# Convolution, pooling and attention mixing layer with a routed mixture of experts

A Trainium2 kernel in Tile, and a series of changes to it. Each change is traced through the code, then its result is given.

A static loop over `ORDER` streams dense weight units from HBM through the `raw` tiles, splits those outside `NATIVE` into high and low parts, and runs the convolution, pooling and attention branches, with their matmuls on TensorE and most of their other arithmetic on ScalarE and VectorE. A router then picks experts, and `for e in range(NE)` runs 32 of them: a one-hot gather, two up halves, the activation, the down product and a scatter. Each expert reads 12 weight units from `ring`, whose chunks live in tagged homes that `used(n)` reloads once their last unit has been read. The four PSUM banks `acc` collect the residual, the bias and every expert's output, and a final layer norm stores the result. Waits are generated from the recorded accesses of each tile, and a tile of a one-slot tag waits until the tag's earlier tile has had its last access.

## The inputs

The reference program's inputs, by name, type and shape:

~~~text
x: float32 [1, 256, 1024]
mem: float32 [1, 256, 1024]
mem_ln_g: float32 [1024]
mem_ln_b: float32 [1024]
w_in: float32 [1, 1024, 9216]
b_in: float32 [1, 9216]
conv_a_w: float32 [1, 31, 1024]
conv_a_b: float32 [1, 1024]
ln_a_g: float32 [1, 1024]
ln_a_b: float32 [1, 1024]
w_a_out: float32 [1, 1024, 1024]
b_a_out: float32 [1, 1024]
conv_b_w: float32 [1, 3, 1024]
w_b_out: float32 [1, 1024, 1024]
pool_w: float32 [1, 4, 256, 256]
pool_scale: float32 [1, 1024]
w_mix_out: float32 [1, 1024, 1024]
ln1_g: float32 [1, 1024]
ln1_b: float32 [1, 1024]
w_xq: float32 [1, 1024, 1024]
w_xk: float32 [1, 1024, 1024]
w_xv: float32 [1, 1024, 1024]
w_xo: float32 [1, 1024, 1024]
ln2_g: float32 [1, 1024]
ln2_b: float32 [1, 1024]
router_w: float32 [1, 1024, 32]
router_b: float32 [1, 32]
w_gu: float32 [1, 32, 1024, 2048]
b_gu: float32 [1, 32, 2048]
w_down: float32 [1, 32, 1024, 1024]
b_down: float32 [1, 32, 1024]
ln3_g: float32 [1, 1024]
ln3_b: float32 [1, 1024]
~~~

## The kernel

This version passes the check below. Parts that the changes do not touch are left out, as marked.

~~~python
from contextlib import ExitStack
from collections import deque
import numpy as np
import concourse.bass as bass
import concourse.tile as tile
from concourse import mybir
from concourse.bass import ds
from concourse._compat import with_exitstack
FP = mybir.dt.float32
FR = mybir.dt.float32r
BF = mybir.dt.bfloat16
I32 = mybir.dt.int32
AF = mybir.ActivationFunctionType
OP = mybir.AluOpType
AX = mybir.AxisListType.X
PSUM = bass.MemoryType.PSUM
D = 1024
T = 256
NE = 32
TAPS = 31
CAP = 64
ALPHA = float(2.0 ** 0.25)
EPS = 1e-5
LIMIT = 7.0
SWISH = 1.702
WINS = (2, 4, 8, 16)
PC = {}
# ... lines 28 to 33 left out
NPAR = _n
NPAR1 = PC["router"]
NATIVE_IN = ()
POOL_AFTER = (3, 6)
K_LATE = 0
MEM_H = (1, 2, 4, 5)
TURNS = ((3, (0, 1)), (2, (2, 3)))
AFFINE = 2
# ... lines 42 to 63 left out
ORDER = dense_order()
NU = len(ORDER)
NATIVE = {u for u, (k, a) in enumerate(ORDER) if (k == "xk" and a < 8 - K_LATE) or (k == "xv" and a[1] == 0) or (k == "in" and a in NATIVE_IN)}
UW = 2048
SPLIT = [u for u in range(NU) if u not in NATIVE]
SLOT = {u: i % 3 for i, u in enumerate(SPLIT)}
S3, S2, S1 = (SLOT[u] for u in SPLIT[-3:])
R3, R2, R1 = (f"raw{u % 3}" for u in range(NU - 3, NU))
YS, YN = R1, f"whl{S1}"
NW = NE * 12
FIRST = (("ra0", (0, 1)), ("ra1", (2, 3)), ("rab", (4, 9)), ("re0", (5, 6)), ("re1", (7, 8)), ("C", (10, 11)), ("P", (12, 13)),
         ("raw", (14,)), (f"whl{S3}", (15,)), (f"whl{S2}", (16,)), ("rb", (17,)), ("A", (18, 19)), ("Q", (20, 21)))
WRAP = ("ra0", "ra1", "re0", "re1", "rab", "C", "P", "raw", f"whl{S3}", f"whl{S2}", "rb", "A", "Q")
ONES = ("raw", f"whl{S3}", f"whl{S2}", "rb")
NF = 22
ONES_TO = 120
def later_chunks():
    out, n = [], NF
    while n < NW:
        for h in WRAP:
            if h in ONES and n >= ONES_TO:
                continue
            w = 1 if h in ONES else 2
            if n < NW:
                out.append((h, tuple(range(n, n + w))))
                n += w
    return out
CHUNKS = later_chunks()
assert all(len(c) == 1 or c[0] % 2 == 0 for _, c in CHUNKS)
RE_AT = 106
RE_STEP = 2
EARLY = {u: i for i, u in enumerate(tuple(range(28, 28 + 4 * 10, 4)) + tuple(range(RE_AT, RE_AT + RE_STEP * 8, RE_STEP)))}
RAB_AT = (NU - 11, NU - 10)
C_AT = tuple(range(NU - 8, NU - 4))
P_AT = tuple(range(NU - 4, NU))
SLACK = 4
AHEAD = 3
ASLACK = 0
EARLY_BG = True
OVER_AT, ROWS3_AT = 14, 18
MEM_AT = 8
WARM = (38, 8, 20, 12)
TREE_HOLD = 2
HEAD = ((3, 4), (3, 4), (3, 4), (2, 3))
class Paced:
    def __init__(self, engine, clock, key):
        self._e, self._c, self._k = engine, clock, key
    def __getattr__(self, name):
        f = getattr(self._e, name)
        def call(*args, **kw):
# ... lines 114 to 117 left out
            if self._k == "pe":
# ... lines 119 to 121 left out
                else:
                    t = rate if args[1].dtype == FR else 4 * rate
            elif self._k == "act":
                t = 0.2 + n / 1400.0
            else:
# ... lines 127 to 137 left out
def trunk(ctx, tc, xT, xn, mem, wd, wm, bdn, par, rows, out, upto=None):
    nc = tc.nc
    clock = {"pe": 6.0, "dve": 4.0, "act": 4.0, "step": 0, "hold": 0}
    POOL, SP = nc.gpsimd, nc.sync
    PE, DVE, ACT = (Paced(e, clock, k) for e, k in ((nc.tensor, "pe"), (nc.vector, "dve"), (nc.scalar, "act")))
    ctx.enter_context(tc.manual_schedule())
    perm = ctx.enter_context(tc.tile_pool(name="perm", bufs=1))
    ringA = ctx.enter_context(tc.tile_pool(name="ringA", bufs=1))
    dense = ExitStack()
    early = ExitStack()
    ep = early.enter_context(tc.tile_pool(name="early", bufs=1, side="right"))
    bp = ctx.enter_context(tc.tile_pool(name="big", bufs=1))
    big = {k: None for k in range(9)}
    wp = ctx.enter_context(tc.tile_pool(name="weights", bufs=1))
    dp = dense.enter_context(tc.tile_pool(name="dense", bufs=1))
    pp = dense.enter_context(tc.tile_pool(name="dpsum", bufs=1, space=PSUM))
    def home(tag, shape, dt, name):
        return bp.tile(shape, dt, name=name, tag=tag)
    def hi_lo(tag, name, lead=()):
        t = home(tag, [128, *lead, 8 if not lead else 4, 2, T], FR, name)
        return (t, t[:, :, 0, :], t[:, :, 1, :]) if not lead else t
    raw, whl, whi, wlo = {}, {}, {}, {}
    LOOK = 2
    def load(u):
        raw[u] = wp.tile([128, D], FP, name="raw", tag=f"raw{u % 3}")
        SP.dma_start(out=raw[u], in_=wd[u])
    wpair = wm.rearrange("(n j) p c -> n (j p c)", j=2).rearrange("n (p x) -> n p x", p=128)
    rab = ringA.tile([128, 2, UW], FP, name="rab", tag="rab")
# ... lines 166 to 169 left out
    pooled = [(pools2[:, h, :, 0, :], pools2[:, h, :, 1, :]) for h in range(2)]
    qt = home("Q", [128, 2, UW], FP, "q_t")
    aconv, sa = (qt[:, i].rearrange("p (k t) -> p k t", k=8) for i in range(2))
    x_raw = ep.tile([128, 8, T], FP, name="x_raw", tag="x_raw")
    cprod = ep.tile([128, 8, T], FP, name="cprod")
    pieces = (slice(0, 2), slice(2, 5), slice(5, 8))
    SP.dma_start(out=x_raw[:, pieces[0]], in_=xT[:, pieces[0]])
    load(0)
    SP.dma_start(out=x_raw[:, pieces[1]], in_=xT[:, pieces[1]])
    SP.dma_start(out=x_raw[:, pieces[2]], in_=xT[:, pieces[2]])
    load(1)
    pt = perm.tile([128, NPAR], FP, name="par")
    SP.dma_start(out=pt[:, :NPAR1], in_=par[:, :NPAR1])
    load(2)
    memn = ep.tile([128, 2, D], FP, name="memn", tag="e1")
    def mem_load():
        SP.dma_start(out=memn, in_=mem.rearrange("(c p) d -> p c d", p=128))
    lnp_t = perm.tile([128, 2, 2, 2, 2], FP, name="lnp")
    def lnp(a, k):
        return lnp_t[:, a, k // 4, k % 2, k // 2 % 2:k // 2 % 2 + 1]
    def paired_params(what, i):
        u, j = divmod(i, 2)
        half = slice(64 * u, 64 * u + 64)
        with nc.allow_non_contiguous_dma("a few small vectors"):
            if what == 0:
                b = PC["b_gu"]
                to = pt[half, b:b + 512].rearrange("p (x j y) -> p x j y", j=2, y=4)[:, :, j]
                of = par.rearrange("(r j) c -> j r c", j=2)[j][:, b:b + 512].rearrange("r (x u y) -> r x u y", u=2, y=4)[:, :, u]
                SP.dma_start(out=to, in_=of)
            else:
                for a in range(2):
                    to = lnp_t[half, a, j]
                    of = rows[2 + a].rearrange("(q u f r j) -> u q r f j", q=2, u=2, f=2, r=64, j=2)[u, j]
                    SP.dma_start(out=to, in_=of)
    def pc(name, j, n=1):
        return pt[:, PC[name] + j:PC[name] + j + n]
    jp = dp.tile([128, 128], I32, name="jp", tag="z5")
    POOL.iota(jp, pattern=[[1, 128]], base=0, channel_multiplier=-1)
    ident = perm.tile([128, 128], FP, name="ident")
    DVE.tensor_scalar(ident, jp, 0.0, None, op0=OP.is_equal)
    ones = perm.tile([128, 128], FP, name="ones")
    DVE.memset(ones, 1.0 / D)
    dummy = perm.tile([128, 1], FP, name="dummy")
    eps = perm.tile([128, 1], FP, name="eps")
    DVE.memset(eps, EPS)
    onesb = perm.tile([128, 128], BF, name="onesb")
    DVE.memset(onesb, 1.0)
    below = perm.tile([128, 128], BF, name="below")
    DVE.tensor_scalar(below, jp, 0.0, None, op0=OP.is_gt)
    slots = perm.tile([128, CAP], FP, name="slots")
    POOL.iota(slots, pattern=[[1, CAP]], base=1, channel_multiplier=0, allow_small_or_imprecise_dtypes=True)
    def split(hi, lo, src):
        ACT.activation(hi, src, AF.Copy)
        DVE.tensor_tensor(lo, src, hi, op=OP.subtract)
    pend = []
    def split_late(hi, lo, src):
        pend.append(lambda: split(hi, lo, src))
    def run_pend():
        while pend:
            pend.pop(0)()
    def split_raw(u):
        if u in NATIVE:
            return
        whl[u] = wp.tile([128, 2, D], FR, name="whl", tag=f"whl{SLOT[u]}")
        whi[u], wlo[u] = whl[u][:, 0], whl[u][:, 1]
        split(whi[u], wlo[u], raw[u])
    def tmp(name, dt=FP, w=T):
        return dp.tile([128, w], dt, name=name, tag="t1", bufs=6)
    def pd(name="pd"):
        return pp.tile([128, 512], FP, name=name, tag="pd", bufs=5)
    def ptile(name="pt"):
        return pp.tile([128, 512], FP, name=name, tag="pt", bufs=3)
# ... lines 242 to 256 left out
    def mm_tok(u, acc, hi, lo, rw, kp, first, last):
        for c in range(2):
            for k in range(2):
                kk = 2 * kp + k
                s, e = first and k == 0, last and k == 1
                ts = slice(c * 128, c * 128 + 128)
                ws = slice(k * 512, k * 512 + 512)
                if u in NATIVE:
                    PE.matmul(acc[c], rw[:, kk, ts], raw[u][:, ws], start=s, stop=e)
                else:
                    PE.matmul(acc[c], hi[:, kk, ts], whi[u][:, ws], start=s, stop=False)
                    PE.matmul(acc[c], lo[:, kk, ts], whi[u][:, ws], start=False, stop=False)
                    PE.matmul(acc[c], hi[:, kk, ts], wlo[u][:, ws], start=False, stop=e)
    def mm_quarter(u, acc, hi, lo, half):
        h = whi[u].rearrange("p (k n) -> p k n", k=4)
        l = wlo[u].rearrange("p (k n) -> p k n", k=4)
        for c in range(2):
            ts = slice(c * 128, c * 128 + 128)
            for k in range(4):
                kk = 4 * half + k
                PE.matmul(acc[c], hi[:, kk, ts], h[:, k, :], start=(kk == 0), stop=False)
                PE.matmul(acc[c], hi[:, kk, ts], l[:, k, :], start=False, stop=False)
                PE.matmul(acc[c], lo[:, kk, ts], h[:, k, :], start=False, stop=(kk == 7))
    def keep_warm(p, n):
        for _ in range(n):
            nc.tensor.matmul(p[:, :128], onesb, onesb, start=True, stop=True)
    bg = deque()
    later = {}
    def run_bg(limit):
        while urgent and clock["dve"] < limit:
            urgent.popleft()()
        while clock["dve"] < limit and conv_step():
            pass
        while bg and clock["dve"] < limit and clock["step"] >= clock["hold"]:
            fn, hold = bg.popleft()
            fn()
            if hold:
                clock["hold"] = clock["step"] + hold
    def flush_bg():
        while conv_step():
            pass
        while bg:
            bg.popleft()[0]()
    def bgadd(fn, hold=0):
        bg.append((fn, hold))
    def at(key, fn):
        later.setdefault(key, []).append(fn)
    def ln_rows(at_, j):
        r = at_.rearrange("p (a d) -> p a d", a=2)
        for a in range(2):
            POOL.dma_start(out=r[:, a, :], in_=rows[2 * j + a:2 * j + a + 1, :].to_broadcast([128, D]))
        return r
    def ln_tiles(n):
        st = perm.tile([128, 2, 2, 6], FP, name=f"st{n}", tag="ln_st")
        mv = perm.tile([128, 2, 2], FP, name=f"mv{n}", tag="ln_mv")
        rs = perm.tile([128, 3, 2], FP, name=f"rs{n}", tag="ln_rs")
        return st, mv, rs
    def ln_part(t, c, h, st):
        DVE.bn_stats(out=st[:, c, h, :], in_=t[:, c, h * 512:(h + 1) * 512])
    def ln_scale(c, st, mv, rs, shift):
        c0, c1 = (c, c + 1) if c is not None else (0, 2)
        for k in range(c0, c1):
# ... lines 319 to 321 left out
        if shift:
            DVE.scalar_tensor_tensor(rs[:, 2, c0:c1], mv[:, c0:c1, 0], -1.0, rs[:, 1, c0:c1],
                                     op0=OP.mult, op1=OP.mult)
    def ln_apply(o, t, c, mv, rs, g, b):
        DVE.scalar_tensor_tensor(t[:, c, :], t[:, c, :], mv[:, c, 0:1], g, op0=OP.subtract, op1=OP.mult)
        DVE.scalar_tensor_tensor(o[:, c, :], t[:, c, :], rs[:, 1, c:c + 1], b, op0=OP.mult, op1=OP.add)
    def ln_unit(o, t, c, mv, rs, act):
        if act:
            ACT.activation(o[:, c, :], t[:, c, :], AF.Identity, scale=rs[:, 1, c:c + 1], bias=rs[:, 2, c:c + 1])
        else:
            DVE.tensor_scalar(o[:, c, :], t[:, c, :], mv[:, c, 0:1], rs[:, 1, c:c + 1],
                              op0=OP.subtract, op1=OP.mult)
    def mem_norm(u):
        st, mv, rs = mem_ln = [perm.tile([128] + list(x.shape[1:]), FP, name=f"mem{i}")
                               for i, x in enumerate(ln_tiles(0))]
        def stats(c):
            for h in range(2):
                ln_part(memn, c, h, st)
            DVE.bn_aggr(out=mv[:, c, :], in_=st[:, c])
        def root():
            ACT.activation(rs[:, 0, :], mv[:, :, 1], AF.Sqrt, bias=eps)
        def scale():
            DVE.reciprocal(rs[:, 1, :], rs[:, 0, :])
            DVE.scalar_tensor_tensor(rs[:, 2, :], mv[:, :, 0], -1.0, rs[:, 1, :], op0=OP.mult, op1=OP.mult)
# ... lines 346 to 351 left out
            def ev():
                for d in range(2):
                    k = 2 * j + d
                    ACT.activation(memT[:, k, :], p[:, d, :], AF.Identity, scale=pc("mem_g", k), bias=pc("mem_b", k))
# ... lines 356 to 365 left out
    upad = [ep.tile([128, TAPS - 1 + T], FP, name=f"u{i}") for i in range(8)]
# ... lines 367 to 369 left out
    def conv_first(i):
        for j in (i, i + 1):
            ACT.activation(aconv[:, j, :], upad[j][:, 0:T], AF.Identity, bias=pc("conv_a_b", j),
                           scale=pc("conv_a", j * TAPS))
    def conv_prod(i, k):
        n = prods["n"]
        prods["n"] += 1
        if n == 0:
            prods["buf"] = [cprod, ep.tile([128, 8, T], FP, name="cprod", tag="x_raw")]
# ... lines 379 to 392 left out
    def conv_pair(i):
        ready.append((i, deque(range(TAPS))))
# ... lines 395 to 427 left out
    def ln_a():
# ... lines 429 to 432 left out
        def red(src):
            box["p"] = ptile("mean")[:, :T]
            PE.matmul(box["p"], ones, src(), start=True, stop=True)
# ... lines 436 to 441 left out
        def tree():
            DVE.tensor_tensor(sq[:, 0:2], sq[:, 0:2], sq[:, 2:4], op=OP.add)
            DVE.tensor_tensor(sq[:, 4:6], sq[:, 4:6], sq[:, 6:8], op=OP.add)
            DVE.tensor_tensor(sq[:, 0:2], sq[:, 0:2], sq[:, 4:6], op=OP.add)
            DVE.tensor_tensor(sq[:, 0], sq[:, 0], sq[:, 1], op=OP.add)
        def fin():
# ... lines 448 to 452 left out
            box["y"] = ep.tile([128, 8, T], FP, name="an", tag="x_raw")
# ... lines 454 to 460 left out
        def finish(h):
            s = slice(2 * h, 2 * h + 2)
            y = box["y"][:, s]
            DVE.tensor_tensor(y, y, sq[:, s], op=OP.mult)
            ACT.activation(an_hi[:, s], y, AF.Copy)
        def rest(h):
            s = slice(2 * h, 2 * h + 2)
            DVE.tensor_tensor(an_lo[:, s], box["y"][:, s], an_hi[:, s], op=OP.subtract)
# ... lines 469 to 482 left out
    PADW = 16
    wpad = [dp.tile([128, 2, PADW + T], FP, name=f"wp{i}", tag=f"z{i}") for i in (0, 1, 2, 5)]
# ... lines 485 to 488 left out
    def flush_urgent():
        while urgent:
            urgent.popleft()()
    def pool_in(c, p):
# ... lines 493 to 500 left out
        def grow(k, n):
            src, dst = box["src"], wpad[1 + n % 2]
            DVE.tensor_tensor(dst[:, :, PADW:], src[:, :, PADW:], src[:, :, PADW - k:PADW - k + T], op=OP.add)
            box["src"] = dst
        def fin():
            src = box["src"]
            pf = box["pf"] = dp.tile([128, 2, T], FP, name="pf", tag="z4")
# ... lines 508 to 512 left out
        def out():
            l = (g % 2) * 2
            split_late(pooled[g // 2][0][:, l:l + 2], pooled[g // 2][1][:, l:l + 2], box["pf"])
# ... lines 516 to 535 left out
    cpt = dp.tile([128, 2, 2 + T], FP, name="cp", tag="z3")
    POOL.memset(cpt[:, :, :2], 0.0)
    hold = {}
    def ev_gate_c(i, p):
        t = tmp("gc")
        ACT.activation(t, p, AF.Identity, bias=pc("b_in", 24 + i))
        hold["gc"] = t
# ... lines 543 to 546 left out
        def taps():
            w = lambda k: pc("conv_b", i * 3 + k)
            ACT.activation(t, cv[:, 0:T], AF.Identity, scale=w(0))
            DVE.scalar_tensor_tensor(t, cv[:, 1:1 + T], w(1), t, op0=OP.mult, op1=OP.add)
            DVE.scalar_tensor_tensor(t, cv[:, 2:2 + T], w(2), t, op0=OP.mult, op1=OP.add)
        pend.append(taps)
    def ev_gate_b(i, p):
        t = tmp("bu")
        DVE.scalar_tensor_tensor(t, p, pc("b_in", 16 + i), hold["c3"], op0=OP.add, op1=OP.mult)
        split_late(bu_hi[:, i, :], bu_lo[:, i, :], t)
    state = {}
    def ev_q(i, p):
        h, j = divmod(i, 2)
        if j == 0:
            state["q", h] = dp.tile([128, 2, T], FP, name="q", tag=f"z{h % 2}")
        ACT.activation(state["q", h][:, j, :], p, AF.Copy, scale=1.0 / 16.0)
    def scores(h):
# ... lines 564 to 569 left out
        mx = dp.tile([128, 4], FP, name="mx", tag="mx", bufs=2)
        DVE.tensor_reduce(out=mx[:, 0:2], in_=sp, axis=AX, op=OP.max, negate=True)
        pr = dp.tile([128, 2, T], FP, name="pr", tag=f"z{2 + h % 2}")
# ... lines 573 to 578 left out
    def prob_t(h):
# ... lines 580 to 583 left out
        t = dp.tile([128, 2, T], FP, name="prTs", tag=f"z{4 + h % 2}")
# ... lines 585 to 606 left out
    def router_sums():
        p = ptile("sw")[:, :2 * NE].rearrange("p (a e) -> p a e", a=2)
        PE.matmul(p, ones, state["sw"], start=True, stop=True)
        DVE.tensor_scalar(swg[:, 0, :], p[:, 0, :], float(D), None, op0=OP.mult)
        DVE.scalar_tensor_tensor(swg[:, 1, :], p[:, 1, :], float(D), pc("router_b", 0, NE), op0=OP.mult, op1=OP.add)
    def ln2_stats(c, q):
        DVE.bn_stats(out=state["st2"][:, c, q, :], in_=state["x1"][:, c, q * T:(q + 1) * T])
    def router_turn(j):
# ... lines 615 to 620 left out
        rT = state["rT", j] = dp.tile([128, 2, T], FP, name="rT", tag=f"z{j}")
        ACT.activation(rT[:, 0], p[:, 0], AF.Copy)
        DVE.tensor_copy(out=rT[:, 1], in_=p[:, 1])
    def router_logits(j):
        if j == 0:
            state["lp"] = ptile("lgT")
        for d in range(2):
            k = 2 * j + d
            PE.matmul(state["lp"][:NE, :T], rw[:, k, :], state["rT", j][:, d], start=(k == 0), stop=(k == 7))
    def residual(base, acc, s, c):
        DVE.scalar_tensor_tensor(base[:, c, s], base[:, c, s], ALPHA, acc, op0=OP.mult, op1=OP.add)
    ring = {}
    pools = {}
    waiting = deque()
    def by_partition(to, of):
        to = to.rearrange("p (j f u r) -> p j u f r", j=2, f=2, u=2)
        of = of.rearrange("p (u f r j) -> p j u f r", u=2, f=2, j=2)
        return [(to[:, j], of[:, j]) for j in range(2)]
    def src(n, a, b):
        o = (n % 2) * UW
        return wpair[n // 2, :, o + a:o + b]
    def new_home(h):
        if h == "raw":
            return [wp.tile([128, D], FP, name="ring", tag=t) for t in (R3, R2)]
        pool = ringA if h.startswith("ra") else pools["re"] if h.startswith("re") else pools["rb"] if h == "rb" \
            else wp if h.startswith("whl") else bp
        return pool.tile([128, UW] if h in ONES else [128, 2, UW], FP, name="ring", tag=h)
# ... lines 648 to 657 left out
    def half_load(n, k):
        SP.dma_start(out=ring[n][k], in_=src(n, k * D, (k + 1) * D))
    def chunk_load(h, units, fresh=True):
        if fresh:
            homes.pop(h, None)
        for i, n in enumerate(units):
            place(h, n, i)
        if h == "raw" or units[-1] >= NW - 4:
            for n in units:
                for k in range(2):
                    half_load(n, k)
        elif len(units) == 1:
            SP.dma_start(out=homes[h], in_=src(units[0], 0, UW))
        else:
            SP.dma_start(out=homes[h].rearrange("p j c -> p (j c)"), in_=wpair[units[0] // 2])
    def sigm(p, arg, o):
        ACT.activation(o, p, AF.Sigmoid, bias=pc("b_in", arg))
        return o
# ... lines 676 to 794 left out
    def ln1_affine(c):
        x, r = state["x1"][:, c, :], state["rows1"]
        DVE.tensor_tensor(x, x, r[:, 0, :], op=OP.mult)
        DVE.tensor_tensor(x, x, r[:, 1, :], op=OP.add)
    def ln1_transpose(js):
        if 0 in js:
            _, state["x1_hi"], state["x1_lo"] = hi_lo("C", "x1_hl")
        for j in js:
# ... lines 803 to 808 left out
            t = dp.tile([128, 2, T], FP, name="x1T", tag=f"z{2 + j}")
# ... lines 810 to 819 left out
    def router_early(turns, logits):
        for j in logits:
            router_logits(j)
        for j in turns:
            router_turn(j)
    at(("post", first["xr", (2, 1)]), lambda: router_early((0, 1), ()))
    at(("post", first["xr", (3, 0)]), lambda: router_early((2,), (0, 1)))
    def mem_split(j):
        if j == 0:
            _, state["mem_hi"], state["mem_lo"] = hi_lo("A", "mem_hl")
        s = slice(2 * j, 2 * j + 2)
        split(state["mem_hi"][:, s], state["mem_lo"][:, s], memT[:, s])
    for j in range(4):
        at(("post", first["mix", (0, 0)] + MEM_H[j]), lambda j=j: mem_split(j))
    def rows2_scale():
        ACT.activation(state["rows2"], state["rows2"], AF.Copy, scale=ALPHA)
    at(("post", first["xq", 6]), rows2_scale)
    def preload(func):
        ACT.activation(dummy, eps, func)
    at(("post", first["xo", (3, 0)]), lambda: preload(AF.Sqrt))
# ... lines 840 to 847 left out
    for u in range(NU):
        kind, arg = ORDER[u]
        if u in EARLY:
            n, k = divmod(EARLY[u], 2)
            if k == 0:
                h, us = next((h, us) for h, us in FIRST if n in us)
                place(h, n, us.index(n))
            half_load(n, k)
        for at_, n0, h in ((RAB_AT, 9, "rab"), (C_AT, 10, "C"), (P_AT, 12, "P")):
            if u in at_:
                n, k = divmod(at_.index(u), 2)
                n += n0
                if k == 0:
                    if n0 > 9 and n == n0:
                        homes.pop(h, None)
                    place(h, n, 1 if n == 9 else n - n0)
                half_load(n, k)
        if u == 12:
            SP.dma_start(out=pt[:, NPAR1:PC["b_gu"]], in_=par[:, NPAR1:PC["b_gu"]])
            SP.dma_start(out=pt[:, PC["ln3"]:], in_=par[:, PC["ln3"]:])
        if 14 <= u < 22:
            paired_params(*divmod(u - 14, 4))
        if (kind, arg) == ("pool", 0):
            m = ep.tile([128, 8, T], FP, name="m", tag="e1")
        if (kind, arg) == ("in", 48):
            state["sa"] = sa
        if (kind, arg) == ("a_out", 0):
            flush_bg()
            _, state["m_hi"], state["m_lo"] = hi_lo("C", "m_hl")
        if (kind, arg) == ("mix", (0, 0)):
            early.close()
            pools["re"] = ctx.enter_context(tc.tile_pool(name="ringE", bufs=1, side="right", reuse_waits="tile"))
            state["x1"] = qt[:, 0].rearrange("p (c d) -> p c d", c=2)
            POOL.dma_start(out=state["x1"], in_=xn.rearrange("(c p) d -> p c d", p=128))
        if (kind, arg) == ("mix", (2, 1)):
            state["rows1"] = ln_rows(rab[:, 1], 0)
        if (kind, arg) == ("xq", 0):
            state["st2"] = perm.tile([128, 2, 4, 6], FP, name="st2")
            state["rows2"] = ln_rows(qt[:, 1], 1)
            _, state["o_hi"], state["o_lo"] = hi_lo("A", "o_hl")
        step(u)
    x1, (st, mv, rs) = state["x1"], state["ln"]
    router_logits(2)
    router_turn(3)
# ... lines 892 to 899 left out
    pools["rb"] = ctx.enter_context(tc.tile_pool(name="ringB", bufs=1, reuse_waits="tile"))
    mw = ctx.enter_context(tc.tile_pool(name="moew", bufs=1, reuse_waits="tile"))
    lgT = mw.tile([128, 512], FP, name="lgT", tag="hs")[:NE, :T]
    ACT.activation(lgT, logits, AF.Copy)
    mq = ctx.enter_context(tc.tile_pool(name="mpsum", bufs=1, space=PSUM, reuse_waits="tile"))
    for h, us in FIRST:
        if us[0] > 13:
            waiting.append((h, us))
    for h in ("raw", f"whl{S3}", f"whl{S2}", "rb", "A"):
        chunk_load(*waiting.popleft())
    last_chunk = waiting.popleft()
    waiting.extend(CHUNKS)
    holds = {h: us[-1] for h, us in FIRST}
    holds["rab"] = 9
    def used(n):
        while waiting and holds[waiting[0][0]] <= n:
            h, us = waiting.popleft()
            chunk_load(h, us)
            holds[h] = us[-1]
    yn_t = wp.tile([128, 2, D], FP, name="yn", tag=YN)
# ... lines 920 to 930 left out
    def misc(name="mi"):
        return mq.tile([128, 512], FP, name=name, tag="mi")
    acc = [[mq.tile([128, 512], FP, name=f"acc{c}{h}") for h in range(2)] for c in range(2)]
    lq = misc("lg")
    keep_warm(acc[0][0], WARM[1])
    for c in range(2):
        PE.transpose(lq[:, c * NE:(c + 1) * NE], lgT[:, c * 128:(c + 1) * 128], ident[:NE, :NE])
    sh = [128, 2, NE]
    def rt(name, dt=FP, shape=None):
        return mw.tile(shape or sh, dt, name=name)
    ABSENT, CHOSEN = -3.0e38, 3.0e38
    rtmp = mw.tile([128, 512], FP, name="rtmp", tag="act")
    lgp, rep = (rtmp[:, i * 72:i * 72 + 72].rearrange("p (c e) -> p c e", c=2) for i in range(2))
    need, m8 = (rtmp[:, 144 + i * 16:160 + i * 16].rearrange("p (c e) -> p c e", c=2) for i in range(2))
    POOL.memset(lgp[:, :, NE:], ABSENT)
    POOL.memset(need[:, :, 4:], ABSENT)
    lg = lgp[:, :, :NE]
    for c in range(2):
# ... lines 949 to 955 left out
    selb = rt("selb", BF)
    DVE.tensor_scalar(selb, rep[:, :, :NE], CHOSEN, None, op0=OP.is_equal)
    ngm = rt("ngm", shape=[128, 2])
    left = rt("left", shape=[128, 2])
    DVE.tensor_scalar(ngm, m8[:, :, 0], -1.0, None, op0=OP.mult)
    ex = rt("ex")
    keep_warm(acc[0][0], WARM[2])
    pq = misc("pos")
    PE.matmul(pq[:, 0:NE], below, selb[:, 0, :], start=True, stop=True)
    PE.matmul(pq[:, NE:2 * NE], onesb, selb[:, 0, :], start=True, stop=False)
    PE.matmul(pq[:, NE:2 * NE], below, selb[:, 1, :], start=False, stop=True)
    PE.matmul(pq[:, 2 * NE:3 * NE], onesb, selb[:, 0, :], start=True, stop=False)
    PE.matmul(pq[:, 2 * NE:3 * NE], onesb, selb[:, 1, :], start=False, stop=True)
    posm = rt("posm")
    DVE.scalar_tensor_tensor(posm, pq[:, :2 * NE].rearrange("p (c e) -> p c e", c=2), 1.0, selb,
# ... lines 971 to 974 left out
    def finish_routing():
        for c in range(2):
            ACT.activation(ex[:, c, :], lg[:, c, :], AF.Exp, bias=ngm[:, c:c + 1])
        preload(AF.Sigmoid)
        DVE.tensor_tensor(ex, ex, selb, op=OP.mult)
        DVE.tensor_reduce(out=left, in_=ex, axis=AX, op=OP.add)
# ... lines 981 to 985 left out
    def hpt():
        return mq.tile([128, 512], FP, name="hp", tag="hp", bufs=2)
    def ypt():
        return mq.tile([128, 512], FP, name="yp", tag="yp")
    def onehot(g):
        s4 = [128, 2, 2, CAP]
        G = mw.tile(s4, FP, name="G", tag="G")
        DVE.tensor_tensor(G, posm[:, :, 2 * g:2 * g + 2][:, :, :, None].to_broadcast(s4),
                          slots[:, None, None, :].to_broadcast(s4), op=OP.is_equal)
        xg = mw.tile([128, 8, 2 * CAP], FP, name="xg", tag="xg")
        return xg, G
    def gather(xg, G, p, k0, n, dve=(1, 3, 5, 7)):
        p = p.rearrange("p (d t) -> p d t", d=4)
        for k in range(k0, k0 + n):
            for c in range(2):
                PE.matmul(p[:, k % 4, :], yn[c][:, k * 128:(k + 1) * 128], G[:, c].rearrange("p a b -> p (a b)"),
                          start=(c == 0), stop=(c == 1))
        for k in range(k0, k0 + n):
            if k not in dve:
                ACT.activation(xg[:, k, :], p[:, k % 4, :], AF.Identity, scale=lnp(0, k), bias=lnp(1, k))
            else:
                DVE.tensor_scalar(xg[:, k, :], p[:, k % 4, :], lnp(0, k), lnp(1, k),
                                  op0=OP.mult, op1=OP.add)
    def spread(g, G):
        s4 = [128, 2, 2, CAP]
        Gg = mw.tile(s4, FP, name="Gg", tag="sg")
        DVE.tensor_tensor(Gg, G, gates[:, :, 2 * g:2 * g + 2][:, :, :, None].to_broadcast(s4), op=OP.mult)
        p = misc("gtp")[:, :T].rearrange("p (c t) -> p c t", c=2)
        for c in range(2):
            PE.transpose(p[:, c, :], Gg[:, c].rearrange("p a b -> p (a b)"), ident)
        GT = mw.tile([128, 2, 128], FP, name="GT", tag="GT")
        ACT.activation(GT, p, AF.Copy)
        return GT
    def up_part(hp, xs, w, ks):
        for v, kk in zip(w, ks):
            for h in range(2):
                PE.matmul(hp[64 * h:64 * h + 64, :], xs(kk), v[:, h * 512:(h + 1) * 512],
                          start=(kk == 0), stop=(kk == 7))
    def act_half(hs, bias, act, b):
        hT = misc("hT").rearrange("p (q h t) -> p q h t", q=4, h=2)
        for q in range(4):
            PE.transpose(hT[:, q].rearrange("p a b -> p (a b)"), hs[:, q * 128:(q + 1) * 128], ident)
        hb = mw.tile([128, 512], FP, name="hb", tag="hs").rearrange("p (q h t) -> p q h t", q=4, h=2)
        DVE.tensor_tensor(hb, hT, bias.rearrange("p (q h) -> p q h", h=2)[:, :, :, None]
                          .to_broadcast([128, 4, 2, CAP]), op=OP.add)
        sg = mw.tile([128, 4, CAP], FP, name="sg", tag="sg")
        DVE.tensor_scalar(hb[:, :, 0, :], hb[:, :, 0, :], LIMIT, None, op0=OP.min)
        ACT.activation(sg, hb[:, :, 0, :], AF.Sigmoid, scale=SWISH)
        DVE.tensor_scalar(hb[:, :, 1, :], hb[:, :, 1, :], LIMIT, -LIMIT, op0=OP.min, op1=OP.max)
        DVE.scalar_tensor_tensor(hb[:, :, 1, :], hb[:, :, 1, :], 1.0, hb[:, :, 0, :], op0=OP.add, op1=OP.mult)
        DVE.tensor_tensor(act[:, 4 * b:4 * b + 4, :], hb[:, :, 1, :], sg, op=OP.mult)
    def down(yp, act, w, fs):
        for v, f in zip(w, fs):
            for h in range(2):
                PE.matmul(yp[64 * h:64 * h + 64, :], act[:, f, :], v[:, h * 512:(h + 1) * 512],
                          start=(f == 0), stop=(f == 7))
    def evac_h(hp):
        hs = mw.tile([128, 512], FP, name="hs", tag="hs")
        for o, i_ in by_partition(hs, hp):
            ACT.activation(o, i_, AF.Copy)
        return hs
    def evac_y(ys, yp, po):
        ACT.activation(ys[po:po + 64, 0:512], yp[0:64, :], AF.Copy)
        DVE.tensor_copy(out=ys[po:po + 64, 512:1024], in_=yp[64:128, :])
    def new_ys(name="ys"):
        return wp.tile([128, D], FP, name=name, tag=YS)
    def scatter(GTp, ys, rows_):
        for c in range(2):
            for h in range(2):
                PE.matmul(acc[c][h], GTp[:rows_, c, :], ys[:rows_, h * 512:(h + 1) * 512], start=False, stop=False)
    groups = {0: onehot(0)}
    DVE.tensor_copy(out=cmx, in_=pq[0:1, 2 * NE:3 * NE])
    bd = wp.tile([NE, D], FP, name="bd", tag=YS)
    POOL.dma_start(out=bd, in_=bdn)
    def residual_rows(c):
        ln_apply(x1, x1, c, mv, rs, r2[:, 0, :], r2[:, 1, :])
    def acc_residual(c):
        for h in range(2):
            PE.matmul(acc[c][h], ident, x1[:, c, h * 512:(h + 1) * 512], start=True, stop=False)
    def acc_bias():
        gp = misc("gT")
        for c in range(2):
            PE.transpose(gp[:NE, c * 128:(c + 1) * 128], gates[:, c, :], ident)
        gT = mw.tile([128, 512], FP, name="gT", tag="hs")[:NE, :T]
        ACT.activation(gT, gp[:NE, :T], AF.Copy)
        for c in range(2):
            for h in range(2):
                PE.matmul(acc[c][h], gT[:, c * 128:(c + 1) * 128], bd[:, h * 512:(h + 1) * 512],
                          start=False, stop=False)
    def overflow():
        kw = dict(min_val=0, max_val=T, skip_runtime_bounds_check_because="a count of tokens")
        top = nc.values_load(cnt[0:1, NE:NE + 1], **kw)
        wv = wpair.rearrange("(e v) p x -> e v p x", v=6)
        bg = pt[:, PC["b_gu"]:PC["b_gu"] + 512].rearrange("p (e n) -> p e n", e=NE)
        with tc.If(top > CAP):
            with tc.For_i(0, NE, 1) as e:
                ce = nc.values_load(cnt[0:1, ds(e, 1)], **kw)
                for j in range(1, T // CAP):
                    with tc.If(ce > CAP * j):
                        over_block(e, j, wv, bg)
    def over_block(e, j, wv, bg):
        col = mw.tile([128, 20], FP, name="col", tag="col")
        DVE.tensor_scalar(col[:, 0:2], posm[:, :, ds(e, 1)].rearrange("p c e -> p (c e)"), float(-CAP * j), None,
                          op0=OP.add)
        DVE.tensor_copy(out=col[:, 2:4], in_=gates[:, :, ds(e, 1)].rearrange("p c e -> p (c e)"))
        DVE.tensor_copy(out=col[:, 4:20], in_=bg[:, ds(e, 1), :].rearrange("p e n -> p (e n)"))
        G = late(f"whl{S2}", [128, 2, D], "over")[:, 0, :2 * CAP].rearrange("p (c t) -> p c t", c=2)
        s3 = [128, 2, CAP]
        DVE.tensor_tensor(G, col[:, 0:2][:, :, None].to_broadcast(s3), slots[:, None, :].to_broadcast(s3),
                          op=OP.is_equal)
        xo = mw.tile([128, 512], FP, name="xgo", tag="hs")
        xg = xo.rearrange("p (k t) -> p k t", k=8)
        p = misc("xgo").rearrange("p (d t) -> p d t", d=8)
        for k in range(8):
# ... lines 1100 to 1103 left out
        act = mw.tile([128, 8, CAP], FP, name="act", tag="act")
        def piece(u, k):
            w = pieces_[:, k]
            o = (u % 2) * UW + k * D
            SP.dma_start(out=w, in_=wv[ds(e, 1), u // 2, :, o:o + D].rearrange("e p c -> (e p) c"))
            return w
# ... lines 1110 to 1119 left out
        Gg = mw.tile(s3, FP, name="Ggo", tag="sg")
# ... lines 1121 to 1124 left out
        GT = mw.tile([CAP, 2, 128], FP, name="GTo", tag="hs")
# ... lines 1126 to 1129 left out
    def late(h, shape, name="late"):
        pool, tag = (wp, R3) if h == "raw" else (pools["rb"], h) if h == "rb" else (wp, h) if h.startswith("whl") else (bp, h)
        return pool.tile(shape, FP, name=name, tag=tag)
    todo = []
    ys = None
    for e in range(NE):
        g, i = divmod(e, 2)
        n0 = 12 * e
        if e == OVER_AT:
            overflow()
        if e == ROWS3_AT:
            diag = late("rb", [128, 16, 128], "diag")
            for n in range(16):
                DVE.tensor_scalar(diag[:, n, :], ident, pc("ln3", n), float(D), op0=OP.mult, op1=OP.mult)
            r3 = late(f"whl{S2}", [128, 2, D], "rows3")
        xg, G = groups[g]
        xs = lambda kk: xg[:, kk, i * CAP:(i + 1) * CAP]
        act = mw.tile([128, 8, CAP], FP, name="act", tag="act")
        hp0, hp1 = hpt(), hpt()
        def up(hp, b, q):
            n = n0 + 4 * b + q
            up_part(hp, xs, ring[n], (2 * q, 2 * q + 1))
            used(n)
        def dn(q):
            n = n0 + 8 + q
            down(yp, act, ring[n], (2 * q, 2 * q + 1))
            used(n)
        if e == 0:
            keep_warm(acc[0][0], WARM[3])
            banks = [ypt(), misc("xgp"), hp1]
            def first(k):
                gather(xg, G, banks[k % 3], k, 1, (3, 5, 7))
            residual_rows(0)
            residual_rows(1)
            first(0)
            first(1)
            for k in range(8):
                up_part(hp0, xs, [ring[k // 2][k % 2]], [k])
                if k < 6:
                    first(k + 2)
                if k % 2:
                    used(k // 2)
            for c in range(2):
                acc_residual(c)
            chunk_load(*last_chunk)
        else:
            for q in range(4):
                up(hp0, 0, q)
                if e == ROWS3_AT:
                    a, h = divmod(q, 2)
                    p = ypt()
                    PE.matmul(p, ones, diag[:, 4 * q:4 * q + 4, :].rearrange("p n c -> p (n c)"), start=True, stop=True)
                    ACT.activation(r3[:, a, h * 512:(h + 1) * 512], p, AF.Copy)
        hs0 = evac_h(hp0)
        if e == 0:
            finish_routing()
        for q in range(4):
            up(hp1, 1, q)
            if q == 1:
                act_half(hs0, pc("b_gu", e * 16, 8), act, 0)
            if e == NE - 1:
                c, h = divmod(q, 2)
                PE.matmul(acc[c][h], GT[0:64, c, :], ys[0:64, h * 512:(h + 1) * 512], start=False, stop=False)
        hs1 = evac_h(hp1)
        yp = ypt()
        if e == NE - 1:
            act_half(hs1, pc("b_gu", e * 16 + 8, 8), act, 1)
            dn(0)
        else:
            dn(0)
            act_half(hs1, pc("b_gu", e * 16 + 8, 8), act, 1)
        dn(1)
        for f in todo:
            f()
        todo = []
        if i == 0:
            GT = spread(g, G)
        elif g + 1 < NE // 2:
            groups[g + 1] = onehot(g + 1)
            for k in (0, 4):
                gather(*groups[g + 1], hpt(), k, 4)
        if e == NE - 1:
            GTlo = mw.tile([128, 2, 2, CAP], FP, name="GTlo", tag="G").rearrange("p c a b -> p c (a b)")[:64]
            DVE.tensor_copy(out=GTlo, in_=GT[64:128])
        dn(2)
        if e == 0:
            acc_bias()
        dn(3)
        if e == NE - 1:
            yl_ys = mw.tile([128, 512], FP, name="yl_ys", tag="hs")
            ACT.activation(yl_ys[:, :T], yp[:, :T], AF.Copy)
            DVE.tensor_copy(out=yl_ys[:, T:], in_=yp[:, T:])
            preload(AF.Sqrt)
            break
        if i == 0:
            ys = new_ys()
        evac_y(ys, yp, 64 * i)
        if i == 1:
            todo.append(lambda GT=GT, ys=ys: scatter(GT, ys, 128))
    st, mv, rs = ln_tiles(3)
    o3 = late("rb", [128, 2, D], "o3")
    for c in range(2):
        PE.matmul(acc[c][0], GTlo[:, c, :], yl_ys[0:64, :], start=False, stop=True)
        PE.matmul(acc[c][1], GT[64:128, c, :], yl_ys[64:128, :], start=False, stop=True)
    def stats(c, h):
        DVE.bn_stats(out=st[:, c, h, :], in_=acc[c][h])
    def aggr(c):
        DVE.bn_aggr(out=mv[:, c, :], in_=st[:, c])
    def root(c):
        ACT.activation(rs[:, 0, c:c + 1], mv[:, c, 1:2], AF.Sqrt, bias=eps)
    def inverse(c):
        DVE.reciprocal(rs[:, 1, c:c + 1], rs[:, 0, c:c + 1])
    def cols(h):
        return slice(h * 512, (h + 1) * 512)
    def unit(h):
        ACT.activation(o3[:, 0, cols(h)], acc[0][h], AF.Identity, scale=rs[:, 1, 0:1], bias=rs[:, 2, 0:1])
    def on(engine, h, a, op):
        o = o3[:, 0, cols(h)]
        engine.tensor_tensor(o, o, r3[:, a, cols(h)], op=op)
    def store(queue, c, h):
        queue.dma_start(out=out[c * 128:(c + 1) * 128, cols(h)], in_=o3[:, c, cols(h)])
# ... lines 1251 to 1255 left out
    inverse(0)
    DVE.scalar_tensor_tensor(rs[:, 2, 0:1], mv[:, 0, 0:1], -1.0, rs[:, 1, 0:1], op0=OP.mult, op1=OP.mult)
    unit(0)
    stats(1, 1)
    aggr(1)
    root(1)
    unit(1)
    on(POOL, 0, 0, OP.mult)
    on(POOL, 0, 1, OP.add)
    on(POOL, 1, 0, OP.mult)
    DVE.scalar_tensor_tensor(acc[1][0], acc[1][0], mv[:, 1, 0:1], r3[:, 0, cols(0)], op0=OP.subtract, op1=OP.mult)
    inverse(1)
    DVE.scalar_tensor_tensor(acc[1][1], acc[1][1], mv[:, 1, 0:1], r3[:, 0, cols(1)], op0=OP.subtract, op1=OP.mult)
    for h in range(2):
        DVE.scalar_tensor_tensor(o3[:, 1, cols(h)], acc[1][h], rs[:, 1, 1:2], r3[:, 1, cols(h)], op0=OP.mult, op1=OP.add)
    on(DVE, 1, 1, OP.add)
    for k in ((1, 0), (0, 0), (1, 1), (0, 1)):
        store(nc.scalar if k in ((0, 0), (1, 1)) else SP, *k)
def col_units(w):
    n = w.shape[1] // 128
    return np.asarray(w).reshape(8, 128, n, 128).transpose(2, 1, 0, 3).reshape(n, 128, 1024)
def row_units(w):
    return {(kp, h): np.ascontiguousarray(
        w[kp * 256:(kp + 1) * 256, h * 512:(h + 1) * 512].reshape(2, 128, 512).transpose(1, 0, 2)).reshape(128, 1024)
        for kp in range(4) for h in range(2)}
def quarter_units(w):
    return {(q, k): np.ascontiguousarray(
        w[k * 512:(k + 1) * 512, q * T:(q + 1) * T].reshape(4, 128, T).transpose(1, 0, 2)).reshape(128, 1024)
        for q in (2, 3) for k in range(2)}
def pack(i):
# ... lines 1286 to 1292 left out
    for h in range(2):
        t = [pw[(4 * h + j) // 2].reshape(2, 128, 2, 128)[:, :, j % 2, :].transpose(1, 0, 2) for j in range(4)]
        pu.append(np.stack(t, axis=1).reshape(128, 1024))
    src["pool"] = pu
    wd = np.stack([src[k][a] for k, a in ORDER])
# ... lines 1298 to 1302 left out
    def col(v, n):
        return np.asarray(v).reshape(n, 128).T
    def chw(w, taps):
        return w.reshape(taps, 8, 128).transpose(2, 1, 0).reshape(128, 8 * taps)
# ... lines 1307 to 1321 left out
def kernel(**inputs):
# ... lines 1323 to 1326 left out
    for name, a in pack(inputs):
        a = np.ascontiguousarray(a)
        arrays[f"in_{name}"] = a
        args.append(nc.dram_tensor(f"in_{name}", a.shape, mybir.dt.from_np(a.dtype), kind="ExternalInput").ap())
    args.append(nc.dram_tensor("out_0", (T, D), FP, kind="ExternalOutput").ap())
# ... lines 1332 to 1336 left out
~~~

## The check

Each version is built for the chip and then run in the instruction-level simulator with its race detector on. The run must end, and the outputs must be finite and agree with the reference within bounds. A version can fail by a data race (a PSUM bank conflict among them), a semaphore race, a deadlock, NaN or inf, wrong values, a read of memory that it has not written, or a refusal by the build. The simulator fills memory that was never written with NaN and refuses most reads of bytes that still belong to an earlier tile. Tile gives a tile its slot at its first write; tiles of one tag take their slots in the order in which the code first writes them, while other ready work may be reordered; a deadlock over slots is found when the kernel is built.

## Change 1, to the kernel above

~~~diff
--- before.py
+++ after.py
@@ -100,7 +100,8 @@
 AHEAD = 3
 ASLACK = 0
 EARLY_BG = True
-OVER_AT, ROWS3_AT = 14, 18
+OVER_AT, ROWS3_AT = 16, 18
+BIAS_AT = 12
 MEM_AT = 8
 WARM = (38, 8, 20, 12)
 TREE_HOLD = 2
@@ -187,20 +188,22 @@
     lnp_t = perm.tile([128, 2, 2, 2, 2], FP, name="lnp")
     def lnp(a, k):
         return lnp_t[:, a, k // 4, k % 2, k // 2 % 2:k // 2 % 2 + 1]
-    def paired_params(what, i):
-        u, j = divmod(i, 2)
+    stage = ringA.tile([128, 2, UW], FP, name="stage", tag="ra0")
+    PAIRED = (("b_gu", 512, stage[:, 0, :1024].rearrange("p (j c) -> p j c", j=2)),
+              ("ln2_g", 16, stage[:, 1, :32].rearrange("p (j c) -> p j c", j=2)))
+    def paired_load(u):
         half = slice(64 * u, 64 * u + 64)
         with nc.allow_non_contiguous_dma("a few small vectors"):
-            if what == 0:
-                b = PC["b_gu"]
-                to = pt[half, b:b + 512].rearrange("p (x j y) -> p x j y", j=2, y=4)[:, :, j]
-                of = par.rearrange("(r j) c -> j r c", j=2)[j][:, b:b + 512].rearrange("r (x u y) -> r x u y", u=2, y=4)[:, :, u]
-                SP.dma_start(out=to, in_=of)
-            else:
-                for a in range(2):
-                    to = lnp_t[half, a, j]
-                    of = rows[2 + a].rearrange("(q u f r j) -> u q r f j", q=2, u=2, f=2, r=64, j=2)[u, j]
-                    SP.dma_start(out=to, in_=of)
+            for name, n, to in PAIRED:
+                SP.dma_start(out=to[half], in_=par.rearrange("(r j) c -> r j c", j=2)[:, :, PC[name]:PC[name] + n])
+    def paired_params(u):
+        half = slice(64 * u, 64 * u + 64)
+        b = PC["b_gu"]
+        DVE.tensor_copy(out=pt[half, b:b + 512].rearrange("p (x j y) -> p j x y", j=2, y=4),
+                        in_=PAIRED[0][2][half].rearrange("p j (x u y) -> p j x u y", u=2, y=4)[:, :, :, u])
+        for a in range(2):
+            DVE.tensor_copy(out=lnp_t[half, a].rearrange("p q f j -> p j q f"),
+                            in_=PAIRED[1][2][half].rearrange("p j (a q u f) -> p j a q u f", a=2, q=2, u=2)[:, :, a, :, u])
     def pc(name, j, n=1):
         return pt[:, PC[name] + j:PC[name] + j + n]
     jp = dp.tile([128, 128], I32, name="jp", tag="z5")
@@ -280,6 +283,9 @@
     def keep_warm(p, n):
         for _ in range(n):
             nc.tensor.matmul(p[:, :128], onesb, onesb, start=True, stop=True)
+    def claim(p):
+        for q in range(4):
+            nc.tensor.matmul(p[:, q * 128:(q + 1) * 128], onesb, onesb, start=(q == 0), stop=False)
     bg = deque()
     later = {}
     def run_bg(limit):
@@ -865,8 +871,10 @@
         if u == 12:
             SP.dma_start(out=pt[:, NPAR1:PC["b_gu"]], in_=par[:, NPAR1:PC["b_gu"]])
             SP.dma_start(out=pt[:, PC["ln3"]:], in_=par[:, PC["ln3"]:])
-        if 14 <= u < 22:
-            paired_params(*divmod(u - 14, 4))
+        if u in (13, 14):
+            paired_load(u - 13)
+        if u in (20, 22):
+            at(("post", u), lambda u=u: paired_params((u - 20) // 2))
         if (kind, arg) == ("pool", 0):
             m = ep.tile([128, 8, T], FP, name="m", tag="e1")
         if (kind, arg) == ("in", 48):
@@ -959,7 +967,9 @@
     left = rt("left", shape=[128, 2])
     DVE.tensor_scalar(ngm, m8[:, :, 0], -1.0, None, op0=OP.mult)
     ex = rt("ex")
-    keep_warm(acc[0][0], WARM[2])
+    for c in range(2):
+        for h in range(2):
+            claim(acc[c][h])
     pq = misc("pos")
     PE.matmul(pq[:, 0:NE], below, selb[:, 0, :], start=True, stop=True)
     PE.matmul(pq[:, NE:2 * NE], onesb, selb[:, 0, :], start=True, stop=False)
@@ -1055,13 +1065,12 @@
                 PE.matmul(acc[c][h], GTp[:rows_, c, :], ys[:rows_, h * 512:(h + 1) * 512], start=False, stop=False)
     groups = {0: onehot(0)}
     DVE.tensor_copy(out=cmx, in_=pq[0:1, 2 * NE:3 * NE])
-    bd = wp.tile([NE, D], FP, name="bd", tag=YS)
-    POOL.dma_start(out=bd, in_=bdn)
     def residual_rows(c):
-        ln_apply(x1, x1, c, mv, rs, r2[:, 0, :], r2[:, 1, :])
-    def acc_residual(c):
+        t = x1[:, c, :]
+        DVE.scalar_tensor_tensor(t, t, mv[:, c, 0:1], r2[:, 0, :], op0=OP.subtract, op1=OP.mult)
         for h in range(2):
-            PE.matmul(acc[c][h], ident, x1[:, c, h * 512:(h + 1) * 512], start=True, stop=False)
+            s = slice(h * 512, (h + 1) * 512)
+            DVE.scalar_tensor_tensor(acc[c][h], t[:, s], rs[:, 1, c:c + 1], r2[:, 1, s], op0=OP.mult, op1=OP.add)
     def acc_bias():
         gp = misc("gT")
         for c in range(2):
@@ -1070,7 +1079,7 @@
         ACT.activation(gT, gp[:NE, :T], AF.Copy)
         for c in range(2):
             for h in range(2):
-                PE.matmul(acc[c][h], gT[:, c * 128:(c + 1) * 128], bd[:, h * 512:(h + 1) * 512],
+                PE.matmul(acc[c][h], gT[:, c * 128:(c + 1) * 128], bd[:NE, h * 512:(h + 1) * 512],
                           start=False, stop=False)
     def overflow():
         kw = dict(min_val=0, max_val=T, skip_runtime_bounds_check_because="a count of tokens")
@@ -1155,7 +1164,7 @@
             down(yp, act, ring[n], (2 * q, 2 * q + 1))
             used(n)
         if e == 0:
-            keep_warm(acc[0][0], WARM[3])
+            keep_warm(hp0, WARM[3])
             banks = [ypt(), misc("xgp"), hp1]
             def first(k):
                 gather(xg, G, banks[k % 3], k, 1, (3, 5, 7))
@@ -1163,15 +1172,13 @@
             residual_rows(1)
             first(0)
             first(1)
+            chunk_load(*last_chunk)
             for k in range(8):
                 up_part(hp0, xs, [ring[k // 2][k % 2]], [k])
                 if k < 6:
                     first(k + 2)
                 if k % 2:
                     used(k // 2)
-            for c in range(2):
-                acc_residual(c)
-            chunk_load(*last_chunk)
         else:
             for q in range(4):
                 up(hp0, 0, q)
@@ -1187,6 +1194,8 @@
             up(hp1, 1, q)
             if q == 1:
                 act_half(hs0, pc("b_gu", e * 16, 8), act, 0)
+            if q == 2 and e == 1:
+                GT = spread(g, G)
             if e == NE - 1:
                 c, h = divmod(q, 2)
                 PE.matmul(acc[c][h], GT[0:64, c, :], ys[0:64, h * 512:(h + 1) * 512], start=False, stop=False)
@@ -1202,8 +1211,10 @@
         for f in todo:
             f()
         todo = []
-        if i == 0:
+        if i == 0 and e:
             GT = spread(g, G)
+        elif i == 0:
+            pass
         elif g + 1 < NE // 2:
             groups[g + 1] = onehot(g + 1)
             for k in (0, 4):
@@ -1212,7 +1223,10 @@
             GTlo = mw.tile([128, 2, 2, CAP], FP, name="GTlo", tag="G").rearrange("p c a b -> p c (a b)")[:64]
             DVE.tensor_copy(out=GTlo, in_=GT[64:128])
         dn(2)
-        if e == 0:
+        if e == BIAS_AT:
+            bd = late("raw", [128, D], "bd")
+            POOL.dma_start(out=bd[:NE], in_=bdn)
+        if e == BIAS_AT + 2:
             acc_bias()
         dn(3)
         if e == NE - 1:
~~~

The change stages the paired parameters through `stage` for DVE copies, has DVE write the residual into `acc` after `claim`, and moves the bias load, `acc_bias`, `overflow` and the first `spread`. Two things are to be checked: whether every column of the four `acc` banks has its written-bit set when DVE's residual lands, and whether `paired_params` finishes reading `stage` before a chunk takes tag `ra0`.

`claim` issues four `onesb` matmuls per bank, each 128 columns wide over 128 partitions, with `start=(q == 0)`. The first clears the bank's bits and sets columns 0 to 127; the other three set columns 128 to 511. `acc_residual` with `start=True` is removed, `keep_warm(hp0, WARM[3])` warms another bank, and `scatter` and `acc_bias` use `start=False`. The DVE residual write follows `claim` on the same tile and waits for it. The Trainium skill's PSUM page states that VectorE writes leave these bits alone, so all 512 columns of each bank accumulate onto the residual.

`paired_load` fills `stage` at u = 13 and 14, and the six copies of `paired_params` are attached to steps 20 and 22. `EARLY` maps u = 28 to the first half of unit 0, whose home in `FIRST` is `"ra0"`. That ring tile follows every read of `stage` and waits for them.

`bd` takes tag `R3` at expert 12, and `acc_bias` reads it at expert 14, before `overflow()` at 16. The first `spread` still precedes `onehot(g + 1)` in expert 1.

Verdict: it passes the check.

Result: the version passed the check.

## Change 2, on top of change 1

~~~diff
--- before.py
+++ after.py
@@ -1194,8 +1194,6 @@
             up(hp1, 1, q)
             if q == 1:
                 act_half(hs0, pc("b_gu", e * 16, 8), act, 0)
-            if q == 2 and e == 1:
-                GT = spread(g, G)
             if e == NE - 1:
                 c, h = divmod(q, 2)
                 PE.matmul(acc[c][h], GT[0:64, c, :], ys[0:64, h * 512:(h + 1) * 512], start=False, stop=False)
@@ -1211,10 +1209,8 @@
         for f in todo:
             f()
         todo = []
-        if i == 0 and e:
+        if i == 0:
             GT = spread(g, G)
-        elif i == 0:
-            pass
         elif g + 1 < NE // 2:
             groups[g + 1] = onehot(g + 1)
             for k in (0, 4):
@@ -1231,8 +1227,7 @@
         dn(3)
         if e == NE - 1:
             yl_ys = mw.tile([128, 512], FP, name="yl_ys", tag="hs")
-            ACT.activation(yl_ys[:, :T], yp[:, :T], AF.Copy)
-            DVE.tensor_copy(out=yl_ys[:, T:], in_=yp[:, T:])
+            ACT.activation(yl_ys, yp, AF.Copy)
             preload(AF.Sqrt)
             break
         if i == 0:
@@ -1276,12 +1271,12 @@
     unit(1)
     on(POOL, 0, 0, OP.mult)
     on(POOL, 0, 1, OP.add)
-    on(POOL, 1, 0, OP.mult)
     DVE.scalar_tensor_tensor(acc[1][0], acc[1][0], mv[:, 1, 0:1], r3[:, 0, cols(0)], op0=OP.subtract, op1=OP.mult)
     inverse(1)
     DVE.scalar_tensor_tensor(acc[1][1], acc[1][1], mv[:, 1, 0:1], r3[:, 0, cols(1)], op0=OP.subtract, op1=OP.mult)
     for h in range(2):
         DVE.scalar_tensor_tensor(o3[:, 1, cols(h)], acc[1][h], rs[:, 1, 1:2], r3[:, 1, cols(h)], op0=OP.mult, op1=OP.add)
+    on(DVE, 1, 0, OP.mult)
     on(DVE, 1, 1, OP.add)
     for k in ((1, 0), (0, 0), (1, 1), (0, 1)):
         store(nc.scalar if k in ((0, 0), (1, 1)) else SP, *k)
~~~

The change returns the first `spread` to expert 0, evacuates the last `yp` by one ACT copy, and moves one multiply of `o3` from POOL to DVE. Two things are to be checked: whether `finish_routing` has written `gates` before expert 0's `spread` reads them, and whether `o3[:, 0, cols(1)]` is multiplied once, after `unit(1)` and before its add.

In expert 0 `finish_routing()` is called directly after `hs0 = evac_h(hp0)`. `GT = spread(g, G)` comes later in the same pass, after the four `up(hp1, 1, q)` calls, `dn(0)`, `act_half` and `dn(1)`. Its first instruction reads `gates` after that call in the code, so a read-after-write wait holds it. The `G` it reads is live, because `onehot(g + 1)` takes tag `"G"` next only in expert 1. `GT` keeps its slot until `scatter` runs from `todo` in expert 2, ahead of that pass's own `spread`.

ACT writes `o3[:, 0, cols(1)]` in `unit(1)`. The remaining `on(POOL, ...)` calls name h = 0, columns 0 to 511. Columns 512 to 1023 get one `on(DVE, 1, 0, OP.mult)` and then `on(DVE, 1, 1, OP.add)`. The multiply waits for ACT's write, the add for the multiply, and the store for the add, since each touches the same bytes.

The single ACT copy fills all 128 x 512 elements of `yl_ys`, covering both halves that the last matmuls read.

Verdict: it passes the check.

Result: the version passed the check.

## Change 3, to the kernel above

~~~diff
--- before.py
+++ after.py
@@ -1226,10 +1226,57 @@
         evac_y(ys, yp, 64 * i)
         if i == 1:
             todo.append(lambda GT=GT, ys=ys: scatter(GT, ys, 128))
+    ea, eb = NE - 2, NE - 1
+    gl = ea // 2
+    xg, G = groups[gl]
+    n = NW - 24
+    act_a = mw.tile([128, 8, CAP], FP, name="act", tag="act")
+    act_b = late("raw", [128, D], "act")[:, :8 * CAP].rearrange("p (f t) -> p f t", f=8)
+    halves = []
+    for e, i in ((ea, 0), (eb, 1)):
+        xs = lambda kk, i=i: xg[:, kk, i * CAP:(i + 1) * CAP]
+        for b in range(2):
+            hp = hpt()
+            for q in range(4):
+                up_part(hp, xs, ring[n], (2 * q, 2 * q + 1))
+                used(n)
+                n += 1
+                if (e, b) == (ea, 1):
+                    c, h = divmod(q, 2)
+                    PE.matmul(acc[c][h], GT[:, c, :], ys[:, h * 512:(h + 1) * 512], start=False, stop=False)
+                if (e, b) == (eb, 0) and q == 2:
+                    GT = spread(gl, G)
+                if halves and q == 1:
+                    act_half(*halves.pop())
+            halves.append((evac_h(hp), pc("b_gu", e * 16 + 8 * b, 8), (act_a, act_b)[i], b))
+    GX = mw.tile([128, 2, 2, CAP], FP, name="GX", tag="G").rearrange("p c a b -> p c (a b)")
+    DVE.tensor_copy(out=GX[64:128], in_=GT[0:64])
+    DVE.tensor_copy(out=GX[0:64], in_=GT[64:128])
+    def down_one(yp, act, q):
+        nonlocal n
+        down(yp, act, ring[n], (2 * q, 2 * q + 1))
+        used(n)
+        n += 1
+    yp = ypt()
+    for q in range(4):
+        down_one(yp, act_a, q)
+        if q == 0:
+            act_half(*halves.pop())
+    ya = new_ys("ya")[:, :512]
+    ACT.activation(ya, yp, AF.Copy)
+    yp = hpt()
+    for q in range(4):
+        down_one(yp, act_b, q)
+        if q < 2:
+            PE.matmul(acc[q][0], GT[0:64, q, :], ya[0:64], start=False, stop=False)
+            PE.matmul(acc[q][1], GX[64:128, q, :], ya[64:128], start=False, stop=False)
+    yl_ys = mw.tile([128, 512], FP, name="yl_ys", tag="hs")
+    ACT.activation(yl_ys, yp, AF.Copy)
+    preload(AF.Sqrt)
     st, mv, rs = ln_tiles(3)
     o3 = late("rb", [128, 2, D], "o3")
     for c in range(2):
-        PE.matmul(acc[c][0], GTlo[:, c, :], yl_ys[0:64, :], start=False, stop=True)
+        PE.matmul(acc[c][0], GX[0:64, c, :], yl_ys[0:64, :], start=False, stop=True)
         PE.matmul(acc[c][1], GT[64:128, c, :], yl_ys[64:128, :], start=False, stop=True)
     def stats(c, h):
         DVE.bn_stats(out=st[:, c, h, :], in_=acc[c][h])
@@ -1262,12 +1309,12 @@
     unit(1)
     on(POOL, 0, 0, OP.mult)
     on(POOL, 0, 1, OP.add)
-    on(POOL, 1, 0, OP.mult)
     DVE.scalar_tensor_tensor(acc[1][0], acc[1][0], mv[:, 1, 0:1], r3[:, 0, cols(0)], op0=OP.subtract, op1=OP.mult)
     inverse(1)
     DVE.scalar_tensor_tensor(acc[1][1], acc[1][1], mv[:, 1, 0:1], r3[:, 0, cols(1)], op0=OP.subtract, op1=OP.mult)
     for h in range(2):
         DVE.scalar_tensor_tensor(o3[:, 1, cols(h)], acc[1][h], rs[:, 1, 1:2], r3[:, 1, cols(h)], op0=OP.mult, op1=OP.add)
+    on(DVE, 1, 0, OP.mult)
     on(DVE, 1, 1, OP.add)
     for k in ((1, 0), (0, 0), (1, 1), (0, 1)):
         store(nc.scalar if k in ((0, 0), (1, 1)) else SP, *k)
~~~

The change inserts, after the expert loop, a block computing experts `NE - 2` and `NE - 1` with their own scatters, and moves one `o3` multiply to DVE. Two things are to be checked: whether each expert's output is added to `acc` exactly once over the loop and the block together, and whether `ring[n]` from `NW - 24` on and `groups[gl]` still own their slots when the block reads them.

`for e in range(NE)` still runs experts 30 and 31 before the block computes them again. Expert 30 is added in expert 31's `up(hp1, 1, q)` loop, again by `GT[:, c, :]` with `ys`, and a third time through `ya`. The second addition also reads rows 64 to 127 of `ys`, which expert 30's `evac_y` never wrote.

Slots decide sooner. `later_chunks` gives 18 units per round once the `ONES` homes stop, so `"Q"` takes (360, 361) and then (378, 379). In expert 30, after `ring[361]` is read, `used` calls `chunk_load` for (378, 379). The one slot of `"Q"` belongs to (360, 361) until its last reader, which is now the block, starting at `n = NW - 24` = 360. The kernel enters `tc.manual_schedule()`, and in the code, TensorE's program order, those matmuls follow expert 31's read of `ring[378]`, which needs the waiting load. The load waits for the block, and the block waits for the load.

`GTlo` likewise needs tag `"G"` while `groups[gl]` holds it, but only in expert 31. The slot circle stops the build, so the wrong sums are never computed.

Verdict: it deadlocks.

Result: the version deadlocked.

~~~text
DeadlockException: Deadlock detected!
Tile ring_8975 (needed by I-8976, InstDMACopy from kernel.py::672) is waiting for a slot of tag 'Q' of pool 'big' (bufs=1); all of that tag's slots are held by ring_8784.
If the tiles on a line above must be live at the same time, raise bufs= for their tag or give some of them another tag.
  line 1379, in kernel: with tile.TileContext(nc) as tc:
~~~
